# Two transformer layers: gated convolution, rotary block attention, SiLU feed-forward, RMS norms

A Trainium2 kernel in Tile, and a series of changes to it. Each change is traced through the code, then its result is given.

The kernel carries 512 tokens of width 1024 through a gated convolution, a feed-forward block, three-group attention and a second feed-forward block, with the residual kept in `h`. `nc.sync` loads weights into `raw`, `parts` splits them into F32R halves `wh` and `wl`, and TensorE sums three products per K tile into eight PSUM banks, four under tag `mm` and four under `at`. ScalarE and VectorE empty the banks, and `rsqrt_mean` computes the norm factors mostly on GpSimd. Semaphore waits are derived from each tile access in code order, while `tc.issue_after` only queues instructions behind another one on the same engine. Most SBUF pools open and close with their phases, all of them share 207.84 KiB per partition, in 32-byte units, and each tag with `align_bytes` reserves `LINE` minus 32 bytes more.

## The inputs

The reference program's inputs, by name, type and shape:

~~~text
x: float32 [1, 512, 1024]
positions: int32 [1, 512]
mix_norm_pre: float32 [2, 1024]
mix_norm_post: float32 [2, 1024]
ffn_norm_pre: float32 [2, 1024]
ffn_norm_post: float32 [2, 1024]
ffn_w_gate_up: float32 [2, 1024, 5632]
ffn_w_down: float32 [2, 2816, 1024]
conv_w_in: float32 [1, 1024, 3072]
conv_w: float32 [1, 3, 1024]
conv_w_out: float32 [1, 1024, 1024]
kv_norm: float32 [1024]
w_kv: float32 [1024, 6144]
w_q: float32 [1, 1024, 3072]
w_o: float32 [1, 1024, 1024]
~~~

## The kernel

This version passes the check below.

~~~python
from contextlib import ExitStack, contextmanager, nullcontext
import concourse.bass as bass
import concourse.tile as tile
from concourse import mybir
from concourse._compat import with_exitstack
F32 = mybir.dt.float32
F32R = mybir.dt.float32r
BF16 = mybir.dt.bfloat16
I32 = mybir.dt.int32
U32 = mybir.dt.uint32
AF = mybir.ActivationFunctionType
ALU = mybir.AluOpType
P = 128
T = 512
NT = T // P
D = 1024
KT = D // P
DFF = 2816
NF = DFF // P
HD = 64
NH = 16
NB = 3
QW = NB * NH * HD
NG = 4
EPS = 1e-6
LINE = 256
MAGIC = 12582912.0
RS = (27.0 / 1024.0) ** (1.0 / 15.0)
PI_IN = 3.1415925
TWO_PI = (6.28125, 0.0019350051879882812, 3.0199159819573507e-07)
@with_exitstack
def trunk(
    ctx: ExitStack,
    tc: tile.TileContext,
    x: bass.AP,
    positions: bass.AP,
    mix_norm_pre: bass.AP,
    mix_norm_post: bass.AP,
    ffn_norm_pre: bass.AP,
    ffn_norm_post: bass.AP,
    ffn_w_gate_up: bass.AP,
    ffn_w_down: bass.AP,
    conv_w_in: bass.AP,
    conv_w: bass.AP,
    conv_w_out: bass.AP,
    kv_norm: bass.AP,
    w_kv: bass.AP,
    w_q: bass.AP,
    w_o: bass.AP,
    consts: bass.AP,
    out: bass.AP,
):
    nc = tc.nc
    PSUM = bass.MemoryType.PSUM
    keep = ctx.enter_context(tc.tile_pool(name="keep", bufs=1))
    wp = ctx.enter_context(tc.tile_pool(name="wp", bufs=2))
    dram = ctx.enter_context(tc.tile_pool(name="dram", bufs=2, space=bass.MemoryType.DRAM))
    psum = ctx.enter_context(tc.tile_pool(name="psum", bufs=4, space=PSUM))
    xp = [keep.tile([P, KT * T], F32R, name=n, align_bytes=LINE) for n in ("xh", "xl")]
    xh, xl = (t.rearrange("p (t k n) -> p t k n", t=NT, n=P) for t in xp)
    zh, zl = (t.rearrange("p (k r j) -> p k r j", k=KT, r=4) for t in xp)
    TJ = P // 4
    h = keep.tile([P, NT, D], F32, name="h")
    ident = keep.tile([P, P], F32, name="ident")
    cst = keep.tile([P, 576], F32, name="cst")
    invf, sgn = cst[:, 0:1], cst[:, 1:2]
    maskA, maskB = cst[:, 2:258], cst[:, 258:514]
    cos = keep.tile([P, T], F32, name="cos")
    sin = keep.tile([P, T], F32, name="sin")
    cols = keep.tile([P, 64], F32, name="cols")
    taps, gq, gkv = cols[:, 0:24], cols[:, 24:32], cols[:, 32:40]
    def bank(tag, name):
        return psum.tile([P, T], F32, tag=tag, name=name)
    def split(hi, lo, src):
        return [nc.scalar.copy(hi, src).ins,
                nc.vector.tensor_tensor(lo, src, hi.bitcast(F32), ALU.subtract).ins]
    latest = []
    def load(src, a, b):
        raw = wp.tile([P, a, b], F32, tag="raw", name="raw")
        latest[:] = [nc.sync.dma_start(raw, src).ins]
        return raw
    def parts(src, gain=None, pool=wp, bufs=6):
        _, a, b = src.shape
        wh = pool.tile([P, a, b], F32R, tag="wh", name="wh", bufs=bufs, align_bytes=LINE)
        wl = pool.tile([P, a, b], F32R, tag="wl", name="wl", bufs=bufs, align_bytes=LINE)
        if gain is not None:
            for i in range(0, a, a // 2):
                ks = slice(i, i + a // 2)
                g = gain[:, ks].rearrange("p (a x) -> p a x", x=1)
                nc.vector.tensor_tensor(
                    src[:, ks], src[:, ks], g.broadcast_to([P, a // 2, b]), ALU.mult)
        split(wh, wl, src)
        return wh, wl
    def load_cols(w, c0):
        return load(w[:, c0:c0 + 256].rearrange("(k p) n -> p k n", p=P), KT, 256)
    def feature_mm(jobs, t0, t1, attn):
        outs = []
        for ps, _ in jobs:
            if attn:
                ps = ps.rearrange("p (r j) -> p r j", r=4)[:, :, t0 * TJ:t1 * TJ]
            else:
                ps = ps[:, t0 * P:t1 * P].rearrange("p (t n) -> p t n", n=P)
            outs.append(ps)
        x = [z[:, :, :, t0 * TJ:t1 * TJ] for z in (zh, zl)] if attn else [
            z[:, t0:t1].rearrange("p t k n -> p k t n") for z in (xh, xl)]
        todo = [(k, p) for k in range(KT) for p in range(3)]
        if t1 - t0 < NT:
            todo.sort(key=lambda kp: kp[1])
        for i, (k, p) in enumerate(todo):
            for ps, (_, (wh, wl)) in zip(outs, jobs):
                nc.tensor.matmul(ps, (wh, wl, wh)[p][:, k, :], x[p == 2][:, k],
                                 start=i == 0, stop=i == len(todo) - 1)
    @contextmanager
    def behind(marks):
        with ExitStack() as stack:
            for m in marks:
                stack.enter_context(tc.issue_after(m))
            yield
    def feature_mms(makers, between=None, attn=False, marks=((), ())):
        half = NT // 2
        if between is None:
            pairs = [m() for m in makers]
            for i in range(0, len(pairs), 2):
                feature_mm(pairs[i:i + 2], 0, NT, attn)
            return [ps for ps, _ in pairs]
        pairs = []
        for i in range(len(makers)):
            if i % 2 == 0:
                with behind(marks[i // 2]):
                    pairs += [m() for m in makers[i:i + 2]]
            feature_mm([pairs[i]], 0, half, attn)
            for f in between[i]:
                f()
        for i in range(0, len(pairs), 2):
            feature_mm(pairs[i:i + 2], half, NT, attn)
        return [ps for ps, _ in pairs]
    def makers(tag, raw, gain=None):
        return [lambda j=j: (bank(tag, tag + "f"), parts(raw[:, :, j * P:(j + 1) * P], gain))
                for j in range(2)]
    def token_mm(outs, ah, al, wh, wl, first, last):
        for i, o in enumerate(outs):
            nc.tensor.matmul(o, ah, wh[i], start=first, stop=False)
        for i, o in enumerate(outs):
            nc.tensor.matmul(o, ah, wl[i], start=False, stop=False)
        for i, o in enumerate(outs):
            mm = nc.tensor.matmul(o, al, wh[i], start=False, stop=last)
        return mm.ins
    HALF = [slice(0, 512), slice(512, 1024)]
    def square(pool, y, ssq):
        junk = pool.tile([P, 512], BF16, tag="junk", name="junk")
        return nc.scalar.activation(
            junk, y, AF.Square, scale=1.0 / 32.0, accum_out=ssq).ins
    def rsqrt_mean(pool, ssq, tag, eng=nc.gpsimd):
        a = pool.tile([P, 1], F32, tag=tag + "a", name="a")
        eng.tensor_scalar(a, ssq[:, 0:1], EPS, ssq[:, 1:2], ALU.add, ALU.add)
        yi = pool.tile([P, 1], I32, tag=tag + "y", name="yi")
        eng.tensor_scalar(yi, a.bitcast(I32), -0.5, -553033664.0, ALU.mult, ALU.add)
        y = yi.bitcast(F32)
        t = pool.tile([P, 1], F32, tag=tag + "t", name="t")
        q = pool.tile([P, 1], F32, tag=tag + "q", name="q")
        eng.tensor_scalar(t, y, a, y, ALU.mult, ALU.mult)
        eng.tensor_scalar(q, t, -RS ** 2 * 10.0 / 3.0, t, ALU.add, ALU.mult)
        eng.tensor_scalar(y, q, RS ** 4 * 5.0, y, ALU.add, ALU.mult)
        eng.tensor_scalar(t, y, a, y, ALU.mult, ALU.mult)
        eng.tensor_scalar(y, t, -RS ** 10 * 64.0 / 3.0, y, ALU.add, ALU.mult)
        return y
    def row_gain(pool, g):
        t = pool.tile([P, D], F32, tag="grow", name="grow")
        with tc.issue_after(latest[0]):
            nc.sync.dma_start(t, g.partition_broadcast(P))
        return t
    def norm_x(pool, tt, gain, eng=nc.gpsimd):
        ssq = pool.tile([P, 2], F32, tag="ssx", name="ssx")
        for i, c in enumerate(HALF):
            square(pool, h[:, tt, c], ssq[:, i:i + 1])
        hn = pool.tile([P, D], F32, tag="hg", name="hn", bufs=3)
        r = rsqrt_mean(pool, ssq, "x", eng)
        for i, c in enumerate(HALF):
            if gain is None:
                nc.vector.tensor_scalar(hn[:, c], h[:, tt, c], r, None, ALU.mult)
            else:
                g = gain[i] if isinstance(gain, list) else gain[:, c]
                nc.vector.scalar_tensor_tensor(hn[:, c], h[:, tt, c], r, g, ALU.mult, ALU.mult)
        return hn
    def to_x(tt, hn, attn=False):
        for i, c in enumerate(HALF):
            ps = bank(("mm", "at")[i], "tr").rearrange("p (k t) -> p k t", t=P)
            for k in range(4):
                nc.tensor.transpose(ps[:, k, :], hn[:, c][:, k * P:(k + 1) * P], ident)
            ks = slice(4 * i, 4 * i + 4)
            if attn:
                js = slice(tt * TJ, tt * TJ + TJ)
                ps = ps.rearrange("p k (j r) -> p k r j", r=4)
                split(zh[:, ks, :, js], zl[:, ks, :, js], ps)
            else:
                marks = split(xh[:, tt, ks, :], xl[:, tt, ks, :], ps)
        return None if attn else marks
    class Next:
        def __init__(self, pool, ys, gpost, gpre, n=0):
            self.pool, self.ys, self.n = pool, ys, n
            self.gpost, self.gpre = (g if g is None else row_gain(pool, g) for g in (gpost, gpre))
            self.hn, self.ssq, self.yg, self.marks = {}, {}, {}, {}
        def add(self, tt, n, eng=nc.gpsimd):
            y, c = self.ys[tt][n], HALF[n]
            if n == 0:
                self.ssq[tt] = self.pool.tile([P, 2], F32, tag="ssn", name="ssn")
                self.yg[tt] = self.pool.tile([P, D], F32, tag="hg", name="yg", bufs=3)
            yg = self.yg[tt]
            marks = [square(self.pool, y, self.ssq[tt][:, n:n + 1]),
                     nc.vector.tensor_tensor(yg[:, c], y, self.gpost[:, c], ALU.mult).ins]
            if n == 1:
                self.marks[tt] = marks
                r = rsqrt_mean(self.pool, self.ssq[tt], "n", eng)
                for c in HALF:
                    nc.vector.scalar_tensor_tensor(
                        h[:, tt, c], yg[:, c], r, h[:, tt, c], ALU.mult, ALU.add)
        def norm(self, tt):
            self.hn[tt] = norm_x(self.pool, tt, self.gpre)
        def x(self, tt):
            to_x(tt, self.hn.pop(tt), self.gpre is None)
        def after_half(self, tt, n):
            self.add(tt, n)
            if n == 1:
                self.norm(tt)
            if tt >= 2 and n == self.n:
                self.x(tt - 2)
        def rest(self):
            return {"between": [[], [lambda: self.x(2)], [], [lambda: self.x(3)]],
                    "marks": [self.marks[0], ()]}
    ahead = []
    def in_turn():
        return tc.issue_after(ahead[0]) if ahead else nullcontext()
    def down(apool, act, w, held_pool, after):
        nk = len(act)
        ys = [[bank("mm", f"y{tt}a"), bank("at", f"y{tt}b")] for tt in range(NT)]
        tail = 6
        held = []
        after = after(ys)
        def step(k, tt, a, w, ns=(0, 1)):
            ts = slice(tt * P, (tt + 1) * P)
            wh, wl = w
            return token_mm(
                [ys[tt][n] for n in ns], a[0][:, ts], a[1][:, ts],
                [wh[:, 0, HALF[n]] for n in ns], [wl[:, 0, HALF[n]] for n in ns],
                k == 0, k == nk - 1)
        for k in range(nk):
            if k % 2 == 0:
                raw = load(w[k * P:(k + 2) * P, :].rearrange("(j p) n -> p j n", p=P), 2, D)
            if k == nk - tail:
                hp = held_pool()
            if nk - tail <= k < nk - 4:
                pool, wk = hp, parts(raw[:, k % 2:k % 2 + 1, :], None, hp, tail - 4)
            else:
                pool, wk = apool, parts(raw[:, k % 2:k % 2 + 1, :])
            bufs = tail - 4 if pool is not apool else 4
            ah = pool.tile([P, T], F32R, tag="ah", name="ah", bufs=bufs, align_bytes=LINE)
            al = pool.tile([P, T], F32R, tag="al", name="al", bufs=bufs, align_bytes=LINE)
            split(ah, al, act[k])
            if k < nk - tail:
                for tt in range(NT):
                    step(k, tt, (ah, al), wk)
            else:
                held.append((k, (ah, al), wk))
        for tt in range(NT):
            for n in range(2):
                with in_turn():
                    for k, a, wk in held:
                        mark = step(k, tt, a, wk, (n,))
                    ahead[:] = [mark]
                with in_turn():
                    after.after_half(tt, n)
        return after
    def ffn(layer, pending, after):
        w = ffn_w_gate_up[layer]
        with ExitStack() as phase:
            apool = phase.enter_context(tc.tile_pool(name=f"a{layer}", bufs=4))
            act = []
            for n, bufs in ((1, NF - 12), (0, 12)):
                actp = tc.tile_pool(name=f"act{layer}{n}", bufs=1)
                stack = phase.enter_context(ExitStack())
                pool = stack.enter_context(actp)
                act = [pool.tile([P, T], F32, tag=f"act{k}", name="act")
                       for k in range(bufs)] + act
            for c in range(NF // 2):
                rg = load_cols(w, c * 256)
                ru = load_cols(w, DFF + c * 256)
                mg, mu = makers("mm", rg), makers("at", ru)
                ps = feature_mms(
                    [mg[0], mu[0], mg[1], mu[1]], **(pending.rest() if c == 0 else {}))
                for j in range(2):
                    s = apool.tile([P, T], F32, tag="silu", name="s", bufs=2)
                    nc.scalar.activation(s, ps[2 * j], AF.Silu)
                    nc.vector.tensor_tensor(act[2 * c + j], ps[2 * j + 1], s, ALU.mult)
            def held_pool():
                stack.close()
                return stack.enter_context(tc.tile_pool(name=f"held{layer}", bufs=2))
            return down(apool, act, ffn_w_down[layer], held_pool, after)
    def norm_pool(stack, n):
        return stack.enter_context(tc.tile_pool(name=f"norm{n}", bufs=2, side="right"))
    norm0 = ctx.enter_context(ExitStack())
    with ExitStack() as phase:
        npool = norm_pool(norm0, 0)
        apool = phase.enter_context(tc.tile_pool(name="ac", bufs=4))
        cp = phase.enter_context(tc.tile_pool(name="conv", bufs=1))
        act = [cp.tile([P, T], F32, name=f"conv{k}") for k in range(KT)]
        stack = phase.enter_context(ExitStack())
        up = stack.enter_context(tc.tile_pool(name="u", bufs=1))
        us = [up.tile([P, T + 2], F32, name=f"u{k}") for k in range(4)]
        angles = [up.tile([P, T], F32, name=f"angle{k}") for k in range(4)]
        w = conv_w_in[0]
        first = []
        g0 = npool.tile([1, D], F32, tag="grow", name="g0")
        ones = up.tile([1, P], F32, name="ones")
        rows = up.tile([40, P], F32, name="rows")
        nc.vector.memset(ones, 1.0)
        for tt in range(NT):
            nc.sync.dma_start(h[:, tt, :], x[0, tt * P:(tt + 1) * P, :])
            if tt == 0:
                nc.sync.dma_start(g0, mix_norm_pre[0:1, :])
                nc.sync.dma_start(ident, consts[:, 0:P])
            if tt == 1:
                first.append(load_cols(w, D))
        nc.sync.dma_start(rows[0:24, :], conv_w[0].rearrange("j (c p) -> (j c) p", p=P))
        nc.sync.dma_start(rows[24:32, :], mix_norm_pre[1].rearrange("(c p) -> c p", p=P))
        nc.sync.dma_start(rows[32:40, :], kv_norm.rearrange("(c p) -> c p", p=P))
        zeros = up.tile([P, T], BF16, name="zeros")
        nc.vector.memset(zeros, 0.0)
        idle = bank("at", "idle")
        def warm(n):
            for _ in range(n):
                mark = nc.tensor.matmul(idle, zeros[:, 0:P], zeros, start=True, stop=True).ins
            return mark
        with tc.issue_after(warm(8)):
            gain0 = [bank("mm", "g0a"), bank("at", "g0b")]
            for g, c in zip(gain0, HALF):
                mark = nc.tensor.matmul(g, ones, g0[:, c], start=True, stop=True).ins
        with tc.issue_after(mark):
            mark = warm(1)
        hn0 = [norm_x(npool, tt, gain0, nc.vector) for tt in range(2)]
        with tc.issue_after(mark):
            for tt in range(2):
                marks0 = to_x(tt, hn0[tt])
        def x0(tt):
            with behind(marks0):
                hn = norm_x(npool, tt, gain0)
            to_x(tt, hn)
        for c in range(KT // 2):
            rc = first.pop() if first else load_cols(w, D + c * 256)
            rv = load_cols(w, 2 * D + c * 256)
            *pc, pv0, pv1 = feature_mms(
                makers("mm", rc) + makers("at", rv),
                [[], [lambda: x0(2)], [lambda: x0(3)], []] if c == 0 else None,
                marks=[(), marks0])
            pv = pv0, pv1
            if c == 0:
                ps = bank("mm", "colps")
                nc.tensor.transpose(ps[:, 0:40], rows, ident[0:40, 0:40])
                nc.vector.tensor_copy(cols[:, 0:40], ps[:, 0:40])
                for u in us:
                    nc.vector.memset(u[:, 0:2], 0.0)
            rb = load_cols(w, c * 256)
            pb = feature_mms(makers("at", rb))
            for j in range(2):
                k = 2 * c + j
                u = us[k % 4]
                cs = apool.tile([P, T], F32, tag="silu", name="cs", bufs=2)
                nc.scalar.copy(cs, pc[j])
                nc.vector.tensor_tensor(u[:, 2:T + 2], pv[j], cs, ALU.mult)
                acc = act[k]
                nc.vector.tensor_scalar(acc, u[:, 0:T], taps[:, k:k + 1], None, ALU.mult)
                for s in (1, 2):
                    nc.vector.scalar_tensor_tensor(
                        acc, u[:, s:s + T], taps[:, 8 * s + k:8 * s + k + 1], acc,
                        ALU.mult, ALU.add)
                mark = nc.vector.tensor_tensor(acc, pb[j], acc, ALU.mult)
            if c == 0:
                posi = angles[0].bitcast(I32)
                with tc.issue_after(latest[0]):
                    nc.sync.dma_start(cst[:, 0:514], consts[:, P:])
                    nc.sync.dma_start(posi, positions[0].partition_broadcast(P))
                ang, n, r = angles[1:4]
                with tc.issue_after(mark.ins):
                    nc.vector.tensor_copy(
                        n.rearrange("p (r j) -> p r j", r=4),
                        posi.rearrange("p (j r) -> p r j", r=4))
                    nc.vector.tensor_scalar(ang, n, invf, None, ALU.mult)
                    for dst, turn in ((sin, 0.0), (cos, 0.25)):
                        nc.vector.tensor_scalar(
                            n, ang, 0.15915494309189535, turn, ALU.mult, ALU.add)
                        nc.vector.tensor_scalar(n, n, MAGIC, -MAGIC, ALU.add, ALU.add)
                        nc.vector.scalar_tensor_tensor(r, n, -TWO_PI[0], ang, ALU.mult, ALU.add)
                        nc.vector.scalar_tensor_tensor(r, n, -TWO_PI[1], r, ALU.mult, ALU.add)
                        nc.vector.scalar_tensor_tensor(r, n, -TWO_PI[2], r, ALU.mult, ALU.add)
                        if turn:
                            nc.vector.tensor_scalar(r, r, 1.5707963267948966, None, ALU.add)
                        nc.vector.tensor_scalar(r, r, -PI_IN, PI_IN, ALU.max, ALU.min)
                        nc.scalar.activation(dst, r, AF.Sin)
                    nc.vector.tensor_scalar(sin, sin, sgn, None, ALU.mult)
        stack.close()
        pending = down(
            apool, act, conv_w_out[0],
            lambda: phase.enter_context(tc.tile_pool(name="heldc", bufs=2)),
            lambda ys: Next(npool, ys, mix_norm_post[0], ffn_norm_pre[0]))
    pending = ffn(0, pending, lambda ys: Next(npool, ys, ffn_norm_post[0], None))
    ys = [[None, None] for _ in range(NT)]
    ws = []
    def load_wo(n, *where):
        for c in range(2):
            raw = load(w_o[0][c * 512:(c + 1) * 512, HALF[n]].rearrange(
                "(j p) n -> p j n", p=P), 4, 512)
            for j in range(2):
                ws.append(parts(raw[:, 2 * j:2 * j + 2, :], None, *where))
    def wo_step(k, tt, n):
        wh, wl = ws[4 * n + k // 2]
        return token_mm([ys[tt][n]], xh[:, tt, k, :], xl[:, tt, k, :],
                        [wh[:, k % 2, :]], [wl[:, k % 2, :]], k == 0, k == KT - 1)
    with ExitStack() as inner:
        qkp = inner.enter_context(tc.tile_pool(name="qk", bufs=12))
        tp = inner.enter_context(tc.tile_pool(name="t", bufs=4))
        sp = inner.enter_context(tc.tile_pool(name="s", bufs=1))
        op = inner.enter_context(tc.tile_pool(name="o", bufs=1))
        vp = inner.enter_context(tc.tile_pool(name="v", bufs=1))
        pp = None
        O = op.tile([P, 6, T], F32, name="O")
        def rope(ps, name, g):
            dst = qkp.tile([P, T], F32, tag="qk", name=name)
            sw = tp.tile([P, T], F32, tag="t", name="sw")
            to = "p (b r j) -> p r b j" if g == 0 else "p (r b j) -> p r b j"
            d, w = (z.rearrange(to, r=4, b=NT) for z in (dst, sw))
            y, co, si = (z.rearrange("p (r b j) -> p r b j", r=4, b=NT) for z in (ps, cos, sin))
            for s in range(0, P, 64):
                nc.scalar.copy(w[s:s + 32], y[s + 32:s + 64])
                nc.scalar.copy(w[s + 32:s + 64], y[s:s + 32])
            nc.vector.tensor_tensor(d, y, co, ALU.mult)
            nc.vector.tensor_tensor(w, w, si, ALU.mult)
            nc.vector.tensor_tensor(dst, dst, sw, ALU.add)
            return dst
        def rope_mms(g, i, rest, fill):
            c0 = g * NH * HD + i * 256
            d = []
            ms = []
            for src, gain in ((w_q[0], gq), (w_kv, gkv)):
                tag = "at" if ms and rest else "mm"
                ms += makers(tag, load_cols(src, c0), gain)
                if not rest:
                    d += [rope(ps, f"qk{g}", g) for ps in feature_mms(ms[-2:], None, True)]
                    fill()
            if rest:
                d = [rope(ps, f"qk{g}", g) for ps in feature_mms(ms, attn=True, **rest)]
            return d[0:2], d[2:4]
        def cols0(b):
            return (0, 128) if b == 0 else (256 * b - 128, 256)
        class Heads:
            def __init__(self, i, qk):
                self.i, self.qk = i, qk
                self.pt = [pp.tile([P, 4, (896, 1024)[part]], F32, tag=f"p{part}", name=f"p{part}")
                           for part in range(2)]
                self.st = [sp.tile([P, NT, 4, 2], F32, tag=f"st{part}", name=f"st{part}")
                           for part in range(2)]
                self.vs, self.fs, self.flight, self.o = [], [], [], {}
            def p(self, part, hh, b):
                lo, n = cols0(b) if part == 0 else (256 * b, 256)
                return self.pt[part][:, hh, lo:lo + n]
            def scores(self, part, pr, b2):
                st = self.st[part]
                ps = [bank("at", "s").rearrange("p (b k) -> p b k", b=2) for _ in range(2)]
                for b in (b2, b2 + 1):
                    for e in range(2):
                        if part == 0 and b + e == 0:
                            continue
                        q, k = self.qk[e + 1 if part else 0]
                        kb = b if part else b - 1 + e
                        for h2 in range(2):
                            rw = slice(64 * h2, 64 * h2 + 64)
                            nc.tensor.matmul(
                                ps[h2][:, b - b2, e * P:(e + 1) * P],
                                q[pr][rw, b * P:(b + 1) * P], k[pr][rw, kb * P:(kb + 1) * P],
                                start=True, stop=True)
                    lo = 128 if part == 0 and b == 0 else 0
                    mask = (maskA, maskB)[part]
                    for h2 in range(2):
                        hh = 2 * pr + h2
                        nc.vector.tensor_tensor_reduce(
                            self.p(part, hh, b), ps[h2][:, b - b2, lo:], mask[:, lo:],
                            1.0, -3.0e38, ALU.add, ALU.max, st[:, b, hh, 0:1])
                if b2 == 0:
                    return
                for hh in (2 * pr, 2 * pr + 1):
                    nm = sp.tile([P, NT], F32, tag="nm", name="nm", bufs=4)
                    nc.vector.tensor_scalar(nm, st[:, :, hh, 0], -0.125, None, ALU.mult)
                    for b in range(NT):
                        p = self.p(part, hh, b)
                        nc.scalar.activation(p, p, AF.Exp, bias=nm[:, b:b + 1], scale=0.125,
                                             accum_out=st[:, b, hh, 1:2])
            def factors(self):
                other = []
                flat = [st.rearrange("p b h x -> p b (h x)") for st in self.st]
                ots = [sp.tile([P, NT, 4, 2], F32, tag=f"ot{n}", name=f"ot{n}") for n in range(2)]
                oflat = [o.rearrange("p b h x -> p b (h x)") for o in ots]
                bounce = [dram.tile([T, 8], F32, tag=f"d{n}", name=f"d{n}") for n in range(2)]
                tiles = [d.rearrange("(r b j) x -> r j b x", r=4, b=NT) for d in bounce]
                rows = [d.rearrange("(r p) x -> p r x", p=P) for d in bounce]
                for r in range(4):
                    nc.gpsimd.dma_start(tiles[0][r], flat[0][r * TJ:(r + 1) * TJ])
                nc.gpsimd.dma_start(rows[1], flat[1])
                for r in range(4):
                    nc.gpsimd.dma_start(oflat[0][r * TJ:(r + 1) * TJ], tiles[1][r])
                nc.gpsimd.dma_start(oflat[1], rows[0])
                for part in range(2):
                    a, b = self.st[part], ots[part]
                    ma, la, mb, lb = a[:, :, :, 0], a[:, :, :, 1], b[:, :, :, 0], b[:, :, :, 1]
                    mx = sp.tile([P, NT, 4], F32, tag="mx", name="mx", bufs=2)
                    ea = sp.tile([P, NT, 4], F32, tag="ea", name="ea", bufs=2)
                    eb = sp.tile([P, NT, 4], F32, tag="eb", name="eb", bufs=2)
                    f = sp.tile([P, NT, 4], F32, tag=f"f{part}", name=f"f{part}", bufs=2)
                    nc.vector.tensor_tensor(mx, ma, mb, ALU.max)
                    nc.vector.tensor_tensor(ea, ma, mx, ALU.subtract)
                    nc.vector.tensor_tensor(eb, mb, mx, ALU.subtract)
                    nc.scalar.activation(ea, ea, AF.Exp, scale=0.125)
                    nc.scalar.activation(eb, eb, AF.Exp, scale=0.125)
                    nc.vector.tensor_tensor(f, ea, la, ALU.mult)
                    nc.vector.tensor_tensor(eb, eb, lb, ALU.mult)
                    nc.vector.tensor_tensor(f, f, eb, ALU.add)
                    nc.vector.reciprocal(f, f)
                    nc.vector.tensor_tensor(f, f, ea, ALU.mult)
                    self.fs.append(f)
            def values(self, g):
                raw = load_cols(w_kv, QW + g * NH * HD + self.i * 256)
                w = [parts(raw[:, 4 * j:4 * j + 4, :], gkv[:, 4 * j:4 * j + 4]) for j in range(2)]
                v = vp.tile([P, NT, 256], F32, tag=f"v{g}", name=f"v{g}")
                self.vs.append(v)
                ps = [bank("mm", "vps").rearrange("p (b k) -> p b k", b=2) for _ in range(2)]
                def piece(n):
                    for k in range(KT):
                        wh, wl = (x[:, k % 4, :] for x in w[k // 4])
                        for p in range(3):
                            for m in range(2):
                                nc.tensor.matmul(
                                    ps[m][:, n, :], (zh, zh, zl)[p][:, k, 2 * m + n],
                                    (wh, wl, wh)[p],
                                    start=k == 0 and p == 0, stop=k == KT - 1 and p == 2)
                    if n:
                        for m in range(2):
                            rs = slice(2 * m, 2 * m + 2)
                            if g:
                                nc.scalar.copy(v[:, rs, :], ps[m])
                                continue
                            for r in (2 * m, 2 * m + 1):
                                for b in range(NT):
                                    nc.scalar.copy(
                                        v[r * TJ:(r + 1) * TJ, b, :],
                                        ps[m][b * TJ:(b + 1) * TJ, r - 2 * m, :])
                return [lambda: piece(0), lambda: piece(1)]
            def transposed(self, pr, part, hh, b2):
                trf = bank("at", "tr")
                tr = trf.rearrange("p (b k) -> p b k", b=2)
                trs = tp.tile([P, 2, 256], F32, tag="t", name="trs")
                lo0 = 128 if part == 0 and b2 == 0 else 0
                for b in (b2, b2 + 1):
                    lo = 128 if part == 0 and b == 0 else 0
                    p = self.p(part, hh, b)
                    nc.vector.tensor_scalar(
                        p, p, self.fs[part][:, b, hh:hh + 1], None, ALU.mult)
                    for e in range(lo, 256, P):
                        nc.tensor.transpose(
                            tr[:, b - b2, e:e + P], p[:, e - lo:e - lo + P], ident)
                nc.scalar.copy(trs.rearrange("p a b -> p (a b)")[:, lo0:], trf[:, lo0:])
                return trs
            def times_v(self, pr, part, b2, trs):
                new = pr not in self.o
                if new:
                    self.o[pr] = bank("at", "o")
                o = self.o[pr]
                mark = None
                for b in (b2, b2 + 1):
                    for e in range(2):
                        if part == 0 and b + e == 0:
                            continue
                        for hh in range(2):
                            orow = slice(64 * hh, 64 * hh + 64)
                            vcol = slice(128 * pr + 64 * hh, 128 * pr + 64 * hh + 64)
                            v = self.vs[1 + e][:, b, vcol] if part else self.vs[0][:, b - 1 + e, vcol]
                            out = o[orow].rearrange("p (r j) -> p r j", r=4)
                            rhs = trs[hh][:, b - b2, e * P:(e + 1) * P]
                            if part == 0:
                                out = out[:, :, b * TJ:(b + 1) * TJ]
                                rhs = rhs.rearrange("p (r j) -> p r j", r=4)
                            else:
                                out = out[:, b]
                            first = new and b == 0 and e == 0
                            with tc.issue_after(mark) if mark else nullcontext():
                                m = nc.tensor.matmul(
                                    out, v, rhs, start=first, stop=part == 0 and e == 1,
                                    skip_group_check=True).ins
                            if first:
                                mark = m
                if part == 1 or b2 == 0:
                    return
                k = 2 * self.i + pr
                if k < 6:
                    nc.scalar.copy(O[:, k, :], o)
                else:
                    heads_x(k, o)
            def units(self):
                def unit(pr, part, b2):
                    self.flight.append(((pr, part, b2), [
                        self.transposed(pr, part, hh, b2) for hh in (2 * pr, 2 * pr + 1)]))
                    if len(self.flight) > 1:
                        self.rest()
                return [lambda a=(pr, part, b2): unit(*a)
                        for pr in range(2) for part in (1, 0) for b2 in (0, 2)] + [self.rest]
            def rest(self):
                what, trs = self.flight.pop(0)
                self.times_v(*what, trs)
        def heads_x(k, o):
            split(xh[:, :, k, :].rearrange("p t (j r) -> p t j r", r=4),
                  xl[:, :, k, :].rearrange("p t (j r) -> p t j r", r=4),
                  o.rearrange("p (r t j) -> p t j r", r=4, t=NT))
        todo = []
        def fill():
            for f in todo[:2]:
                f()
            del todo[:2]
        for i in range(NG):
            qk = [rope_mms(g, i, pending.rest() if i == 0 and g == 0 else {}, fill)
                  for g in range(NB)]
            for f in todo:
                f()
            if pp is None:
                norm0.close()
                pp = inner.enter_context(tc.tile_pool(name="p", bufs=1))
            heads = Heads(i, qk)
            todo = [lambda a=(part, pr, b2): heads.scores(*a)
                    for part in range(2) for pr in range(2) for b2 in (0, 2)]
            for g in range(NB):
                for piece in heads.values(g):
                    piece()
                    fill()
            heads.factors()
            todo = heads.units()
        load_wo(0)
        for k in range(6):
            heads_x(k, O[:, k, :])
        for tt in range(NT):
            ys[tt][0] = bank("mm", f"y{tt}")
        steps = [(k, tt) for k in range(6) for tt in range(NT)]
        for n, f in enumerate(todo):
            for s in steps[3 * n:3 * n + 3]:
                wo_step(*s, 0)
            f()
    with ExitStack() as phase:
        npool = norm_pool(phase, 1)
        wo = phase.enter_context(ExitStack())
        wop = wo.enter_context(tc.tile_pool(name="wo", bufs=4))
        pending = Next(npool, ys, mix_norm_post[1], ffn_norm_pre[1], 1)
        load_wo(1, wop, 4)
        for tt in range(NT):
            ys[tt][1] = bank("at", f"y{tt}")
        tail = 7, 0
        for n in range(2):
            for k in range((6, 0)[n], tail[n]):
                for tt in range(NT):
                    wo_step(k, tt, n)
        for tt in range(NT):
            for n in range(2):
                with in_turn():
                    for k in range(tail[n], KT):
                        mark = wo_step(k, tt, n)
                    ahead[:] = [mark]
                with in_turn():
                    pending.after_half(tt, n)
        wo.close()
        class Last(Next):
            def after_half(self, tt, n):
                self.add(tt, n, nc.vector if tt == NT - 1 else nc.gpsimd)
                if n == 1:
                    for c in HALF:
                        nc.sync.dma_start(out[0, tt * P:(tt + 1) * P, c], h[:, tt, c])
        ffn(1, pending, lambda ys: Last(npool, ys, ffn_norm_post[1], None))
_INS = ["x", "positions", "mix_norm_pre", "mix_norm_post", "ffn_norm_pre", "ffn_norm_post",
        "ffn_w_gate_up", "ffn_w_down", "conv_w_in", "conv_w", "conv_w_out", "kv_norm",
        "w_kv", "w_q", "w_o"]
def _consts():
    import numpy as np
    neg = np.float32(-1e30)
    p = np.arange(P)
    c = np.zeros((P, 130 + 512), np.float32)
    c[:, 0:128] = np.eye(P, dtype=np.float32)
    half = HD // 2
    c[:, 128] = (10000.0 ** (-(np.arange(half, dtype=np.float32)) / np.float32(half))).astype(np.float32)[p % half]
    c[:, 129] = np.where(p % HD < half, -1.0, 1.0)
    q, k = p[:, None], p[None, :]
    tq, tk = (4 * (z % 32) + z // 32 for z in (q, k))
    c[:, 130:258] = np.where(tk >= tq, 0, neg)
    c[:, 258:386] = np.where(tk <= tq, 0, neg)
    c[:, 386:514] = np.where(k <= q, 0, neg)
    c[:, 514:642] = np.where((k <= q) & (k % 4 == q % 4), 0, neg)
    return c
def kernel(**inputs):
    import numpy as np
    import concourse.bacc as bacc
    from concourse.bass_utils import run_bass_kernel_spmd
    nc = bacc.Bacc("TRN2", target_bir_lowering=False, num_devices=1)
    arrays, args = {}, []
    given = {n: np.ascontiguousarray(inputs[n]) for n in _INS}
    given["consts"] = _consts()
    for name, a in given.items():
        arrays[f"in_{name}"] = a
        args.append(nc.dram_tensor(f"in_{name}", a.shape, mybir.dt.from_np(a.dtype), kind="ExternalInput").ap())
    args.append(nc.dram_tensor("out_0", (1, T, D), F32, kind="ExternalOutput").ap())
    with tile.TileContext(nc, schedule_with_timeline_sim=True) as tc:
        trunk(tc, *args)
    r = run_bass_kernel_spmd(nc, [arrays], core_ids=[0])
    return r.results[0]["out_0"]
~~~

## The check

Each version is built for the chip and then run in the instruction-level simulator with its race detector on. The run must end, and the outputs must be finite and agree with the reference within bounds. A version can fail by a data race (a PSUM bank conflict among them), a semaphore race, a deadlock, NaN or inf, wrong values, a read of memory that it has not written, or a refusal by the build. The simulator fills memory that was never written with NaN and refuses most reads of bytes that still belong to an earlier tile. Tile gives a tile its slot at its first write; tiles of one tag take their slots in the order in which the code first writes them, while other ready work may be reordered; a deadlock over slots is found when the kernel is built.

## Change 1, to the kernel above

~~~diff
--- before.py
+++ after.py
@@ -310,8 +310,8 @@
         w = conv_w_in[0]
         first = []
         g0 = npool.tile([1, D], F32, tag="grow", name="g0")
-        ones = up.tile([1, P], F32, name="ones")
-        rows = up.tile([40, P], F32, name="rows")
+        ones = npool.tile([1, P], F32, name="ones", bufs=1)
+        rows = npool.tile([40, P], F32, name="rows", bufs=1)
         nc.vector.memset(ones, 1.0)
         for tt in range(NT):
             nc.sync.dma_start(h[:, tt, :], x[0, tt * P:(tt + 1) * P, :])
~~~

The one-partition `ones` and the 40-partition `rows` move from the pool `up`, closed before the convolution's `down`, to single-slot tiles of `npool`, which stays open until `norm0.close()`. Two things are to be checked: whether every pool open beside `npool` up to that close, above all those of `ffn(0)`, still fits in SBUF, and whether `ones` and `rows` keep slots no other `npool` tile shares.

`norm0.close()` stands in the attention loop, so `npool` is open throughout `ffn(0)`. Per partition `keep` holds 55 KiB and `wp` 64. `npool` holds 22.625: `grow` 8, `hg` 12, `junk` 2, and ten small tags of two 32-byte slots. Few partitions save nothing: `ones` and `rows` take 512 bytes each on every partition, making 23.625. `a0` takes 20, and the first pass of `for n, bufs in ((1, NF - 12), (0, 12)):` opens ten 2 KiB tiles, 20 more. Six aligned tags reserve 224 bytes each, 1.3125 KiB.

That is 183.9375 KiB. The second pass opens `act00`, twelve 2 KiB tiles: 207.9375. The Trainium skill's page "SBUF — State Buffer" leaves about 208 KiB, of which the pools get 207.84, so `act00` lacks 96 bytes. The larger held pool would not fit either, but it opens later, in `down`.

`ones` and `rows` have tags that no other `npool` tile uses, with one slot each, so no slot is shared. The build stops on space.

Verdict: the build refuses it.

Result: the version was refused by the build.

~~~text
ValueError: Not enough space for pool "act00" with 24 kb per partition, max_allocated=0 in MemoryType.SB. There was 23.90625 kb per partition left
  Pool allocated at kernel.py:281
  line 712, in kernel: trunk(tc, *args)
~~~

## Change 2, to the kernel above

~~~diff
--- before.py
+++ after.py
@@ -350,7 +350,7 @@
             *pc, pv0, pv1 = feature_mms(
                 makers("mm", rc) + makers("at", rv),
                 [[], [lambda: x0(2)], [lambda: x0(3)], []] if c == 0 else None,
-                marks=[(), marks0])
+                marks=[()] + [marks0] * 3)
             pv = pv0, pv1
             if c == 0:
                 ps = bank("mm", "colps")
@@ -672,10 +672,10 @@
         wo.close()
         class Last(Next):
             def after_half(self, tt, n):
-                self.add(tt, n, nc.vector if tt == NT - 1 else nc.gpsimd)
+                self.add(tt, n)
                 if n == 1:
-                    for c in HALF:
-                        nc.sync.dma_start(out[0, tt * P:(tt + 1) * P, c], h[:, tt, c])
+                    for q, c in zip((nc.sync, nc.scalar if tt == NT - 1 else nc.sync), HALF):
+                        q.dma_start(out[0, tt * P:(tt + 1) * P, c], h[:, tt, c])
         ffn(1, pending, lambda ys: Last(npool, ys, ffn_norm_post[1], None))
 _INS = ["x", "positions", "mix_norm_pre", "mix_norm_post", "ffn_norm_pre", "ffn_norm_post",
         "ffn_w_gate_up", "ffn_w_down", "conv_w_in", "conv_w", "conv_w_out", "kv_norm",
~~~

The `marks` list given to the first `feature_mms` grows to four entries, and `Last` runs every `rsqrt_mean` on `nc.gpsimd` and issues the last token tile's second output half from `nc.scalar`. Two things are to be checked: whether `marks[i // 2]` selects for each pair the ordering edges it needs, and whether the `nc.scalar` DMA waits for the final write of its half of `h`.

`makers("mm", rc) + makers("at", rv)` gives four makers, and `feature_mms` reads `marks[i // 2]` only under `if i % 2 == 0:`, at `i` 0 and 2. Index 0 is `()` and index 1 is `marks0`, the ScalarE copy and VectorE subtract that end `to_x(1, ...)`. The two value makers therefore split their weights behind that tile on both engines, and entries 2 and 3 are never read. For `c` above 0 `between` is `None`, and the function returns before reading `marks`.

`self.add(tt, n)` puts `rsqrt_mean` on `nc.gpsimd`, whose operands are all SBUF tiles of `npool`; tiles 0 to 2 take that path anyway. VectorE then writes both halves of `h[:, tt, c]` from `yg` and `r`, and only afterwards does the code trace the two DMAs.

For `tt` 3 the `nc.scalar` DMA reads columns 512 to 1023 of `h`, a read after VectorE's write, so a wait is derived. The ScalarE squares feeding `r` precede it and wait on nothing behind it. The two DMAs write disjoint columns of `out`.

Verdict: it passes the check.

Result: the version passed the check.

## Change 3, to the kernel above

~~~diff
--- before.py
+++ after.py
@@ -62,12 +62,12 @@
     TJ = P // 4
     h = keep.tile([P, NT, D], F32, name="h")
     ident = keep.tile([P, P], F32, name="ident")
-    cst = keep.tile([P, 576], F32, name="cst")
+    cst = keep.tile([P, 2 + 512], F32, name="cst")
     invf, sgn = cst[:, 0:1], cst[:, 1:2]
     maskA, maskB = cst[:, 2:258], cst[:, 258:514]
     cos = keep.tile([P, T], F32, name="cos")
     sin = keep.tile([P, T], F32, name="sin")
-    cols = keep.tile([P, 64], F32, name="cols")
+    cols = keep.tile([P, 40], F32, name="cols")
     taps, gq, gkv = cols[:, 0:24], cols[:, 24:32], cols[:, 32:40]
     def bank(tag, name):
         return psum.tile([P, T], F32, tag=tag, name=name)
@@ -323,7 +323,7 @@
         nc.sync.dma_start(rows[0:24, :], conv_w[0].rearrange("j (c p) -> (j c) p", p=P))
         nc.sync.dma_start(rows[24:32, :], mix_norm_pre[1].rearrange("(c p) -> c p", p=P))
         nc.sync.dma_start(rows[32:40, :], kv_norm.rearrange("(c p) -> c p", p=P))
-        zeros = up.tile([P, T], BF16, name="zeros")
+        zeros = npool.tile([P, T], BF16, tag="zeros", name="zeros", bufs=1)
         nc.vector.memset(zeros, 0.0)
         idle = bank("at", "idle")
         def warm(n):
@@ -355,7 +355,7 @@
             if c == 0:
                 ps = bank("mm", "colps")
                 nc.tensor.transpose(ps[:, 0:40], rows, ident[0:40, 0:40])
-                nc.vector.tensor_copy(cols[:, 0:40], ps[:, 0:40])
+                nc.vector.tensor_copy(cols, ps[:, 0:40])
                 for u in us:
                     nc.vector.memset(u[:, 0:2], 0.0)
             rb = load_cols(w, c * 256)
@@ -376,7 +376,7 @@
             if c == 0:
                 posi = angles[0].bitcast(I32)
                 with tc.issue_after(latest[0]):
-                    nc.sync.dma_start(cst[:, 0:514], consts[:, P:])
+                    nc.sync.dma_start(cst, consts[:, P:])
                     nc.sync.dma_start(posi, positions[0].partition_broadcast(P))
                 ang, n, r = angles[1:4]
                 with tc.issue_after(mark.ins):
~~~

`cst` shrinks to 514 columns and `cols` to 40, both now written whole, and `zeros` moves from `up` to a single-slot tile of `npool`. Two things are to be checked: whether every slice of `cst` and `cols` lies inside the new widths and matches its source's shape, and whether SBUF holds `npool` with `zeros` beside `ffn(0)`'s pools, counting padding before `LINE`-aligned tiles.

`cst` is read through columns 0, 1, `2:258` and `258:514`, all inside 514. `_consts` makes 130 + 512 = 642 columns, so `consts[:, P:]` has 514, the shape of the whole tile. `cols` serves `0:24`, `24:32` and `32:40`, and the copy brings the 40 columns of `ps[:, 0:40]`. Both trims hold.

In 32-byte units `cst` falls from 2304 bytes to 2080 and `cols` from 256 to 160, 320 bytes saved. `zeros` costs 1024 bytes in `npool`, open through `ffn(0)`. `keep` becomes 54.6875 KiB and `npool` 23.625. With `wp` 64, `a0` 20, ten `act` tiles at 20 and six aligned tags at 224 bytes, 1.3125, the sum is 183.625. `act00` adds 24 and fits at 207.625.

At `k == nk - tail`, `held_pool` closes `act00` and opens `held0`: `wh` and `wl` twice at 4 KiB, `ah` and `al` twice at 2 KiB, 24 KiB, plus 224 bytes for each of four aligned tags, 24.875. The total is 208.5 KiB, above the roughly 208 usable, so the build cannot place `held0`.

Verdict: the build refuses it.

Result: the version was refused by the build.

~~~text
ValueError: Not enough space for pool "held0" with 24.875 kb per partition, max_allocated=0 in MemoryType.SB. There was 24.21875 kb per partition left
  Pool allocated at kernel.py:296
  line 712, in kernel: trunk(tc, *args)
~~~
